# A change to a kernel

A Trainium2 kernel in raw Bass. Each change is traced through the code before it is run; then its result is given, and at the end why.

## The inputs

From the reference program:

~~~python
D_MODEL = 2048
BATCH = 1
SEQ = 256
DEPTH = 1
HEAD_DIM = 128
DIL_GROUPS = ((128, 1), (512, 4), (2048, 16))
HEADS_PER_DIL_GROUP = 4
N_HEADS_A = HEADS_PER_DIL_GROUP * len(DIL_GROUPS)
N_HEADS_B = 4
WIDTH_A = N_HEADS_A * HEAD_DIM
WIDTH_B = N_HEADS_B * HEAD_DIM
A_OUT = HEADS_PER_DIL_GROUP * HEAD_DIM
D_IN = 3 * WIDTH_A + 3 * WIDTH_B + 2 * D_MODEL
D_FF = 5632
CONV_WIDTH = 3
PLE_DIM = 256
BLOCK = 128
RMS_EPS = 1e-6
ALIBI_MAX = 8.0
DEPTH_2 = 2
CTX_LEN = 256
GRID_W = 64
EPS = 1e-6
POOL_WINDOWS = (2, 4, 8, 16)
POOL_W = D_MODEL // 2
POOL_GROUP = POOL_W // len(POOL_WINDOWS)
CONV_W = D_MODEL // 2
CONV_K = 3
EVEN_IN = 2 * POOL_W + 4 * CONV_W
HG_DK = 128
HG_HEADS = D_MODEL // HG_DK
HG_DV = D_MODEL // HG_HEADS
HG_K = HG_HEADS * HG_DK
HG_V = HG_HEADS * HG_DV
ODD_IN = 3 * HG_K + 2 * HG_V
CHUNK = 64
N_EVEN = (DEPTH_2 + 1) // 2
N_ODD = DEPTH_2 // 2
_drawn_inputs = setup_inputs
def setup_inputs(seed=0):
    out = dict(first_inputs(seed))
    for name, value in second_inputs(seed + 1).items():
        if name != "x":
            out[name + "_2"] = value
    return out
def setup_inputs(seed=0):
    import zlib
    import numpy as np
    out = dict(_drawn_inputs(seed))
    spreads = {}
    factors = {'conv_b': 6.645,
     'ctx_2': 4.322,
     'c_ctx_2': 5.385,
     'ada_b_2': 5.484,
     'post_g_2': 4.877,
     'ev_pool_scale_2': 5.483,
     'ev_conv_b_2': 33.071,
     'od_onorm_g_2': 7.424,
     'lb_logits_2': 4.428}
    for name, (base, spread) in spreads.items():
        noise = np.random.default_rng([zlib.crc32(name.encode()), seed]).standard_normal(out[name].shape)
        drawn = base * np.exp(spread * noise) if base else spread * noise
        out[name] = __import__('jax').numpy.asarray(drawn.astype(out[name].dtype))
    for name, factor in factors.items():
        out[name] = (out[name] * factor).astype(out[name].dtype)
    return out
~~~

## The kernel

This version passes the check below. Parts that the changes do not touch are left out, as marked.

~~~python
import numpy as np
import concourse.bass as bass
from concourse import mybir
F32 = mybir.dt.float32
F32R = mybir.dt.float32r
BF16 = mybir.dt.bfloat16
I32 = mybir.dt.int32
ALU = mybir.AluOpType
ACT = mybir.ActivationFunctionType
AX = mybir.AxisListType
D = 2048
T = 256
NT = D // 128
DFF = 5632
NF = DFF // 128
EPS = 1e-6
QS = 1.0 / float(np.sqrt(128.0))
RING, SPLIT, AHEAD = 5, 4, 3
ADA_BATCH = ((0, 0, 12), (1, 0, 11), (1, 11, 12))
ADA_LAG, LATER = 3, 2
FILL_B, FILL_D = 5, 3
RESIDUAL = {"b": 0, "c": 1, "f": 2, "fc": 3, "i": 4}
VEC = {}
def _place():
    at = 0
    for name, n in (("g_mix_pre", 16), ("g_ffn_pre", 16),
                    ("pre0", 16), ("pre1", 16), ("post0", 16), ("post1", 16), ("pscale", 8),
                    ("ecw", 24), ("ecb", 8), ("cw", 264), ("cb", 88), ("onorm", 16),
                    ("lb", 96), ("adab", 96), ("c", 32)):
        VEC[name] = at
        at += n
    return at
NVEC = _place()
CB = {"ident": 0, "tri": 128, "ms": 256, "rst": 128}
NCB = 640
class Chunk:
    pass
class Pair:
    pass
class Group:
    pass
class Plan:
    def __init__(self):
        self.chunks, self.splits, self.by = [], [], {}
        self.sets, self.uses = 0, [0, 0]
        self.rate = self.due = 0.0
        self.units, self.limit, self.products = 0, 0, 0
        self.held, self.later, self.mains = [], [], 0
        self.pool_every = 0
        self.n_lo = {"dve": 0, "pool": 0}
    def chunk(self, src, kt, cols):
        ch = Chunk()
        ch.src, ch.kt, ch.cols, ch.i = src, kt, cols, None
        return ch
    def stream(self, ch, split=False, behind=None):
        ch.c = len(self.chunks)
        ch.slot, ch.landed = ch.c % RING, 16 * (ch.c // RING + 1)
        ch.behind = behind or ch
        if split:
            ch.i = len(self.splits)
            ch.lane = "pool" if self.pool_every and ch.i % self.pool_every == 0 else "dve"
            self.n_lo[ch.lane] += 1
            ch.n_lo = self.n_lo[ch.lane]
            self.splits.append(ch)
            at = self.splits[ch.i - AHEAD].c if ch.i >= AHEAD else 0
            old = self.chunks[ch.c - RING] if ch.c >= RING else None
            ch.place = -1 if ch.i < 2 else max(at, old.behind.c if old and old.i is None else 0)
        self.chunks.append(ch)
    def group(self, name, W, c0, cols, K, N, tm=False, raw=False, part=None, quiet=(), fill=0):
        kt = min(K, 1024 // cols)
        first = part is None or part[0] == 0
        G = Group()
        G.cols, G.K, G.kt, G.N, G.tm, G.raw, G.first = cols, K, kt, N, tm, raw, first
        G.j0, G.j1 = part or (0, K // kt)
        if first:
            G.s = self.sets % 2
            self.sets += 1
            G.use = self.uses[G.s]
            self.uses[G.s] += 1
        else:
            old = self.by[name[:-1]]
            G.s, G.use = old.s, old.use
        G.freed, G.base = G.use + 1, 2 * G.s
        G.chunks, G.after, G.turns, G.fill = [], [], [], []
        for j in range(G.j0, G.j1):
            rows = W[j * kt * 128:(j + 1) * kt * 128, c0:c0 + cols]
            ch = self.chunk(rows.rearrange("(k p) c -> p k c", p=128), kt, cols)
            G.chunks.append(ch)
            self.stream(ch, not raw)
            self.mains += 1
            while self.held and self.held[0][0] <= self.mains:
                for x in self.held.pop(0)[1].chunks:
                    self.stream(x, behind=x.behind)
            if fill and j == 2:
                G.fill = self.ada(fill)
                for u in G.fill:
                    for x in u.chunks:
                        self.stream(x, behind=G.chunks[0])
                    self.count(*u.chunks)
                self.count(*G.chunks)
            elif not fill or j > 2:
                self.count(ch)
            self.due += 0 if j in quiet else self.rate
            G.after.append(self.ada(int(self.due)))
            self.due -= int(self.due)
            for u in G.after[-1]:
                self.count(*u.chunks)
                for x in u.chunks:
                    x.behind = ch
                self.held.append((self.mains + LATER, u))
            G.turns.append([b for c, b in self.later if self.mains >= c])
            self.later = [(c, b) for c, b in self.later if c > self.mains]
        G.done = G.chunks[-1].n
        self.by[name] = G
        return G
    def count(self, *chunks):
        for ch in chunks:
            self.products += 1
            ch.n = self.products
    def ada(self, n):
        made = []
        for _ in range(n):
            if self.units == self.limit:
                break
            u = Pair()
            u.g, u.j = divmod(self.units, 4)
            self.units += 1
            u.batch, (l, m0, m1) = next((b, x) for b, x in enumerate(ADA_BATCH) if u.g < 12 * x[0] + x[2])
            m = u.g - 12 * l
            u.at = m - m0
            u.first, u.last = u.at == u.j == 0, u.j == 3 and m == m1 - 1
            u.chunks = [self.chunk(self.W_ada[l][i * 256:(i + 1) * 256, m * 512:(m + 1) * 512].rearrange(
                "(k p) c -> p k c", p=128), 2, 512) for i in (2 * u.j, 2 * u.j + 1)]
            if u.last and u.batch < 2:
                self.later.append((self.mains + ADA_LAG, u.batch))
            made.append(u)
        return made
    def spread(self, upto, chunks):
        self.limit = upto
        self.rate, self.due = (upto - self.units) / chunks, 0.5
def schedule(A):
    p = Plan()
    p.W_ada = A["ada_w"]
    for g in range(12):
        p.group(f"in{g}", A["w_in"], g * 512, 512, NT, T, tm=g in (6, 7, 8, 11))
    for g in range(8):
        p.group(f"gate{g}", A["w_in"], 6144 + g * 512, 512, NT, T)
    p.pool_every = 3
    for g in range(4):
        p.group(f"ba{g}", A["w_ba"], g * 512, 512, 4, T)
        p.group(f"bb{g}", A["w_bb"], g * 512, 512, 4, T)
    p.pool_every = 0
    p.spread(48, 320)
    for g in range(4):
        p.group(f"out{g}", A["w_out"], g * 512, 512, NT, T, tm=True, quiet=range(4, 8) if g == 3 else ())
    p.spread(48, 281)
    for g in range(11):
        for half in range(2):
            first = g + half == 0
            p.group(f"up{2 * g + half}", A["w_up"], half * DFF + g * 512, 512, NT, T,
                    quiet=range(8) if first else (), fill=FILL_B if first else 0)
    for g in range(4):
        p.group(f"down{g}", A["w_down"], g * 512, 512, NF, T, tm=True)
    assert p.units == p.limit
    for g in range(4):
        p.group(f"ple{g}", A["w_ple_in"], g * 512, 512, 2, T, tm=True, raw=True)
    for g in range(4):
        p.group(f"pg{g}", A["w_ple_gate"], g * 512, 512, NT, T, tm=True)
    p.spread(92, 92)
    W = A["ev_w_in"]
    for j in range(4):
        p.group(f"av{j}", W, 256 * j, 256, NT, 2 * T, tm=True, quiet=() if j else range(4), fill=0 if j else FILL_D)
        if j == 0:
            p.spread(92, 85)
        p.group(f"bx{j}", W, 2048 + 256 * j, 256, NT, 2 * T)
        p.group(f"pw{j}", A["ev_pool_w"][j], 0, 256, 2, 2 * T, raw=True)
        p.group(f"bc{j}", W, 4096 + 256 * j, 256, NT, 2 * T)
        p.group(f"bb_{j}", W, 3072 + 256 * j, 256, NT, 2 * T)
        p.group(f"bg{j}", W, 5120 + 256 * j, 256, NT, 2 * T)
        p.group(f"ag{j}", W, 1024 + 256 * j, 256, NT, 2 * T)
    for g in range(4):
        p.group(f"ev{g}", A["ev_w_out"], g * 512, 512, NT, 2 * T, tm=True).base = 4 * (1 - g % 2)
    assert p.units == p.limit
    p.limit, p.rate = 96, 0.0
    W = A["od_w_in"]
    for j in range(8):
        p.group(f"q{j}", W, 6144 + 256 * j, 256, NT, T, fill=0 if j else 4)
        if j == 0:
            p.group(f"g{j}", W, 8192 + 256 * j, 256, NT, T)
        p.group(f"v{j}", W, 4096 + 256 * j, 256, NT, 2 * T, tm=True)
        p.group(f"zf{j}", W, 256 * j, 256, NT, 2 * T)
        if j > 0:
            p.group(f"g{j}", W, 8192 + 256 * j, 256, NT, T)
        p.group(f"zb{j}", W, 2048 + 256 * j, 256, NT, 2 * T)
    W = A["od_w_out"]
    for g in range(2):
        p.group(f"o{g}", W, g * 512, 512, NT, T, tm=True, part=(0, 7))
    for g in range(2):
        p.group(f"o{g}b", W, g * 512, 512, NT, T, tm=True, part=(7, 8))
    for g in range(2, 4):
        p.group(f"o{g}", W, g * 512, 512, NT, T, tm=True)
    p.places = {}
    for ch in p.splits:
        p.places.setdefault(ch.place, []).append(ch)
    return p
class Norm:
    def __init__(self, m, row, at, blocks, parts):
        S = m.S
        self.blocks, self.parts = blocks, parts
        self.ss = m.SN[:, at:at + blocks * parts].rearrange("p (b j) -> p b j", b=blocks)
        self.rs = m.SN[:, at + blocks * parts:at + blocks * (parts + 1)]
        self.s_sq, self.s_sum = S(row + "_sq"), S(row + "_sum")
        self.s_root, self.s_rs = S(row + "_root"), S(row + "_rs")
        self.n_sq, self.n = m.norms.get(row, (0, 0))
        m.norms[row] = (self.n_sq + blocks * parts, self.n + 1)
class Split:
    def __init__(self, m, row, hi, lo, n):
        S = m.S
        self.hi, self.lo, self.n = hi, lo, n
        self.s_h, self.s_l = S(row + "_h"), S(row + "_l")
        self.n_l = m.rows.get(row, 0)
        m.rows[row] = self.n_l + n
class Turned(Split):
    def __init__(self, m, row, hi, lo, scaled, hn, t):
        super().__init__(m, row, hi, lo, NT)
        S = m.S
        self.s_n, self.s_p = S(row + "_n"), S(row + "_p")
        self.scaled, self.hn, self.t = scaled, hn, t
        self.n_p, self.n_n = m.turns.get(row, (0, 0))
        m.turns[row] = (self.n_p + NT, self.n_n + 4 * scaled)
    def bank(self, m, k):
        return m.PS[4 + k % 2][:, 0:T]
def cut(t, a=None, b=None):
    if a is None:
        return lambda k: t[:, k, :]
    return lambda k: t[:, k, a:b]
class Memory:
    def __init__(self, nc, A):
        self.nc, self.A = nc, A
        self.sems, self.norms, self.rows, self.turns = {}, {}, {}, {}
        S = self.S = self.sem
        self.base = (nc.sbuf_base + 31) // 32 * 32
        self.plan = schedule(A)
        self.PS = [nc.alloc_psum_tensor(f"ps{i}", [128, 512], F32) for i in range(8)]
        at = 0
        self.raw = [self.sb(f"raw_{i}", [128, 1024], F32, at + 4 * i) for i in range(RING)]
        at += 4 * RING
        self.whi = [self.sb(f"whi{i}", [128, 1024], F32R, at + 4 * i) for i in range(SPLIT)]
# ... lines 249 to 263 left out
        self.G = self.sb("G", [128, 128], F32, at + 0.75)
# ... lines 265 to 271 left out
        F = self.F = at + 16
# ... lines 273 to 329 left out
        N = 2 * T
# ... lines 331 to 366 left out
        scratch = nc.dram_tensor("gains", (128, 128), F32)
# ... lines 368 to 371 left out
    def sem(self, name):
        if name not in self.sems:
            self.sems[name] = self.nc.alloc_semaphore(name)
        return self.sems[name]
    def sb(self, name, shape, dt, kb):
        return self.nc.alloc_sbuf_tensor_at(name, shape, dt, offset=self.base + int(round(kb * 1024)))
    def halves(self, name, n, width, kb):
        return (self.sb(name + "h", [128, n, width], F32R, kb),
                self.sb(name + "l", [128, n, width], F32R, kb + n * width / 256))
    def ring(self, tag, kb):
        return [self.sb(f"{tag}{i}", [128, T], F32, kb + i) for i in range(3)]
    def v(self, name, k=0, n=1):
        a = VEC[name] + k
        return self.vec[:, a:a + n]
    def shift(self, l, w, k):
        a = (l * 2 + w) * 48 + k
        return self.M[:, a:a + 1]
    def coef(self, l, what, w, k):
        a = 64 * l + 32 * what + 16 * w + k
        return self.G[:, a:a + 1]
    def gain_row(self, l, w):
        a = 4 * l + 2 + w
        return self.gain_rows[a:a + 1, :]
    def oms(self, d, k):
        return self.LB[:, 32 + 16 * d + k:33 + 16 * d + k]
    def ds(self, n):
        return self.PS[5 + n % 2][:, 128 * (n // 2):128 * (n // 2) + 128]
ORDER = ([4, 5, 6, 7, 0, 1, 2, 3], [7, 6, 5, 4, 3, 2, 1, 0])
class Engine:
    def __init__(self, m, e):
        self.m, self.S, self.e, self.plan = m, m.S, e, m.plan
        self.beside, self.serial, self.made = [], False, -1
    def pump(self):
        for g in self.beside[0:1] if self.serial else list(self.beside):
            if next(g, "end") == "end":
                self.beside.remove(g)
    def finish(self, *gens):
        for g in gens or list(self.beside):
            while g in self.beside:
                h = self.beside[0] if self.serial else g
                if next(h, "end") == "end":
                    self.beside.remove(h)
    def chunks(self, name, prep=None, ahead=0):
        G = self.plan.by[name]
        for j, ch in enumerate(G.chunks):
            if prep is not None:
                prep.upto(min((G.j0 + j + 1) * G.kt - 1 + ahead, G.K - 1))
            self.upto(ch.c)
            self.pump()
            if self.serial and G.N == 512:
                self.pump()
            self.units(G.after[j])
            for b in G.turns[j]:
                self.ada_turn(b)
        return G
    def upto(self, c):
        if c > self.made:
            self.made = c
            self.splits(c)
    def early(self, name):
        self.upto(self.plan.by[name].chunks[0].c)
    def ada_turn(self, b):
        pass
    def units(self, units):
        for u in units:
            self.ada(u)
def sync(m, e):
# ... lines 439 to 442 left out
    for ch in plan.chunks:
        if ch.c >= RING:
            old = plan.chunks[ch.c - RING]
            if old.i is None:
                e.wait_ge(S("mm"), old.n)
            else:
                e.wait_ge(S("lo_" + old.lane), old.n_lo)
        dst = m.raw[ch.slot][:, 0:ch.kt * ch.cols].rearrange("p (k c) -> p k c", k=ch.kt)
        e.dma_start(dst, ch.src).then_inc(S(f"raw{ch.slot}"), 16)
    out = m.A["out"].rearrange("(b p) d -> p b d", p=128)
    for n in range(8):
# ... lines 454 to 457 left out
class Pool(Engine):
    def ada(self, u):
        pass
    def splits(self, c):
        m, S, e = self.m, self.S, self.e
        for ch in self.plan.places.get(c, ()):
            if ch.lane == "pool":
                n = ch.kt * ch.cols
                e.wait_ge(S("hi"), ch.i + 1)
                e.tensor_tensor(m.wlo[ch.i % SPLIT][:, 0:n], m.raw[ch.slot][:, 0:n],
                                m.whi[ch.i % SPLIT][:, 0:n].bitcast(F32), ALU.subtract).then_inc(S("lo_pool"), 1)
def gpsimd(m, e):
    S, A, plan = m.S, m.A, m.plan
    P = Pool(m, e)
    G = plan.by["in11"]
# ... lines 473 to 475 left out
    for g in range(6, 8):
        G = P.chunks(f"gate{g}")
# ... lines 478 to 482 left out
    for g in range(4):
        P.chunks(f"ba{g}")
        G = P.chunks(f"bb{g}")
# ... lines 486 to 491 left out
    G = plan.by["ple3"]
# ... lines 493 to 515 left out
class Operand:
    def __init__(self, hi, lo, sem, at, turn=None):
        self.hi, self.lo, self.sem, self.at, self.seen, self.turn = hi, lo, sem, at, 0, turn
        if turn is not None:
            turn(0)
            turn(1)
    def wait(self, e, k):
        if self.at(k) > self.seen:
            self.seen = self.at(k)
            e.wait_ge(self.sem, self.seen)
            if self.turn is not None and k + 2 < NT:
                self.turn(k + 2)
def made(split):
    return Operand(split.hi, split.lo, split.s_l, lambda k: split.n_l + k + 1)
class Tensor(Engine):
    def splits(self, c):
        pass
    def group(self, name, X, late=None):
        m, S, e = self.m, self.S, self.e
        G = self.plan.by[name]
        width = G.cols if G.tm else G.N
        per = 512 // width
        count = G.N // 128 if G.tm else G.cols // 128
        for j, ch in enumerate(G.chunks):
            if late is not None and (G.j0 + j + 1) * G.kt > late:
                self.finish()
            self.pump()
            n = ch.kt * ch.cols
            if ch.i is None:
                e.wait_ge(S(f"raw{ch.slot}"), ch.landed)
                ws = [m.raw[ch.slot]]
            else:
                e.wait_ge(S("lo_" + ch.lane), ch.n_lo)
                ws = [m.whi[ch.i % SPLIT], m.wlo[ch.i % SPLIT]]
            ws = [w[:, 0:n].rearrange("p (k c) -> p k c", k=ch.kt) for w in ws]
            if j == 0 and G.first and G.use:
                e.wait_ge(S(f"set{G.s}"), G.use)
            for k in range(G.kt):
                kk = (G.j0 + j) * G.kt + k
                if self.serial and G.N == 512 and 2 * k == G.kt:
                    self.pump()
                X.wait(e, kk)
                for i in range(count):
                    first = kk == 0 and i % per == 0
                    c = slice(i * 128, (i + 1) * 128)
                    o = m.PS[G.base + i // per][:, (i % per) * width:(i % per + 1) * width]
                    if G.tm:
                        terms = [(X.hi(kk)[:, c], ws[0][:, k, :])]
                        if not G.raw:
                            terms += [(X.lo(kk)[:, c], ws[0][:, k, :]), (X.hi(kk)[:, c], ws[1][:, k, :])]
                    else:
                        terms = [(ws[0][:, k, c], X.hi(kk))]
                        if not G.raw:
                            terms += [(ws[1][:, k, c], X.hi(kk)), (ws[0][:, k, c], X.lo(kk))]
                    for t, (a, b) in enumerate(terms):
                        last = kk == G.K - 1 and t == len(terms) - 1
                        mm = e.matmul(o, a, b, start=first and t == 0, stop=last, skip_group_check=True)
            mm.then_inc(S("mm"), 1)
            self.units(G.after[j])
            for b in G.turns[j]:
                self.ada_turn(b)
    def ada(self, u):
        m, S, e = self.m, self.S, self.e
        if u.first:
            if u.batch == 0:
                e.wait_ge(S("bankz"), 2)
                e.wait_ge(S("c_silu"), 2)
            elif u.batch == 2:
                G = self.plan.by["ev2"]
                e.wait_ge(S(f"set{G.s}"), G.freed)
        for ch in u.chunks:
            e.wait_ge(S(f"raw{ch.slot}"), ch.landed)
        for i, ch in enumerate(u.chunks):
            W = m.raw[ch.slot][:, :].rearrange("p (k c) -> p k c", k=2)
            for k in range(2):
                r, n = 32 * (2 * i + k), 4 * u.j + 2 * i + k
                if u.batch < 2:
                    rows, X = 24, m.Sw[:, n, 22 - 2 * u.at:46 - 2 * u.at]
                else:
                    rows, X = 2, m.Sv[:, 2 * n:2 * n + 2]
                mm = e.matmul(m.PS[6 + u.batch % 2][r:r + rows, :], X, W[:, k, :],
                              start=u.first, stop=u.last, skip_group_check=True)
            mm.then_inc(S("mm"), 1)
    def fill(self, name):
        for u in self.plan.by[name].fill:
            self.ada(u)
    def ada_turn(self, b):
        m, S, e = self.m, self.S, self.e
        e.wait_ge(S("ada_R"), b + 1)
        for i in range(4):
            t = e.transpose(m.PS[6 + b % 2][:, 128 * i:128 * i + 128], m.R[b][:, 128 * i:128 * i + 128], m.ident)
        t.then_inc(S("ada_tr"), 1)
    def turn(self, X, k, ready=None):
# ... lines 609 to 614 left out
        if X.n_l + k > 1:
            e.wait_ge(X.s_l if X.t is None else X.s_h, X.n_l + k - 1)
        for b in range(2):
            if X.scaled:
# ... lines 619 to 623 left out
    def turned(self, X):
        return Operand(X.hi, X.lo, X.s_l, lambda k: X.n_l + k + 1, lambda k: self.turn(X, k))
    def gains(self, l):
        m, S, e = self.m, self.S, self.e
        e.wait_ge(S("mods"), (1, 3)[l])
        e.transpose(m.PS[4][:, 0:128], m.G[:, :], m.ident).then_inc(S("gt"), 1)
    def attention_a(self):
        m, S, e = self.m, self.S, self.e
        G = self.plan.by["in11"]
# ... lines 633 to 670 left out
    def attention_b(self):
        m, S, e = self.m, self.S, self.e
        tri = m.cst[:, CB["tri"]:CB["tri"] + 128]
        B = m.PS[7]
        G = self.plan.by["in11"]
# ... lines 676 to 700 left out
    def pooling(self, j):
        m, S, e = self.m, self.S, self.e
        G = self.plan.by[f"av{j}"]
# ... lines 704 to 708 left out
        for ct in range(2):
            for w in range(2):
                for tk in range(2):
                    t = e.matmul(m.PS[4 + ct][:, w * 256:w * 256 + 256], m.AV[:, 2 * w + tk, ct * 128:ct * 128 + 128],
                                 m.MM[:, 2 * w + tk, :], start=w == 0 and tk == 0, stop=tk == 1, skip_group_check=True)
        t.then_inc(S("pl_mm"), 1)
        yield
        yield
    def direction(self, j, d):
        m, S, e = self.m, self.S, self.e
        n = 2 * j + d
        PS = m.PS
# ... lines 721 to 726 left out
        def turn(h):
            e.wait_ge(S("kd"), n + 1)
            if h:
                e.wait_ge(S("scm"), 2 * n + 1)
            elif d:
                e.wait_ge(S("scm"), 2 * n)
            elif j:
                e.wait_ge(S("og"), j)
            for i in range(4):
                t = e.transpose(PS[4][:, i * 128:i * 128 + 128], m.hA[:, h, i * 128:i * 128 + 128], m.ident)
            t.then_inc(S("tr"), 1)
        def states(h):
            x = 2 * n + h
            e.wait_ge(S("kdT"), x + 1)
            G = self.plan.by[f"v{j}"]
# ... lines 742 to 757 left out
        def outputs(h):
            x = 2 * n + h
            e.wait_ge(S("ss"), x + 1)
            if d == 0 and h == 0:
                if j:
                    e.wait_ge(S("ot"), j)
                else:
                    e.wait_ge(S("ada_red"), 3)
            for c in range(4):
                r, k = 64 * (c % 2), 256 * h + 128 * (c // 2)
                e.matmul(PS[7][r:r + 64, k:k + 128], m.QD[:, h, c * 64:c * 64 + 64], m.ST[:, h, c, :],
                         start=d == 0 and h == 0 and c < 2, stop=False, skip_group_check=True)
            for i in range(2):
                k = 256 * h + 128 * i
# ... lines 772 to 786 left out
    def readout(self, j):
        m, S, e = self.m, self.S, self.e
        yield
        yield
        yield
        e.wait_ge(S("ot"), j + 1)
        e.wait_ge(S("scm"), 4 * j + 4)
        for i in range(4):
            t = e.transpose(m.PS[4][:, 128 * i:128 * i + 128], m.OT[:, i, :], m.ident)
        t.then_inc(S("otr"), 1)
        yield
def tensor(m, e):
    S, plan = m.S, m.plan
    P = Tensor(m, e)
    e.wait_ge(S("ld_cst"), 16)
    X = P.turned(m.U)
# ... lines 803 to 808 left out
    XA, XB = made(m.YA), made(m.YB)
# ... lines 810 to 812 left out
    X = Operand(cut(m.MIXh), cut(m.MIXl), S("mix_l"), lambda k: k // 4 + 1)
# ... lines 814 to 816 left out
    X = P.turned(m.V)
    for g in range(22):
        P.group(f"up{g}", X)
    X = Operand(cut(m.ACh), cut(m.ACl), S("pr_l"), lambda k: k // 4 + 1)
    for g in range(4):
        P.group(f"down{g}", X)
    X = Operand(cut(m.PF), None, S("ld_pf"), lambda k: 16)
    for g in range(4):
        P.group(f"ple{g}", X)
    def context():
        for _ in range(9):
            yield
        P.gains(0)
        yield
        yield
        yield
        e.wait_ge(S("gt_c"), 1)
        for k in range(NT):
            P.turn(m.XC, k)
            yield
    P.beside = [context()]
    X = P.turned(m.XG)
# ... lines 839 to 844 left out
    X = Operand(cut(m.HCh), cut(m.HCl), X0.sem, X0.at, None)
    X.turn = X0.turn
    for j in range(4):
        P.group(f"av{j}", X)
        g = P.pooling(j)
        P.beside.append(g)
        P.group(f"bx{j}", X)
        P.finish(g)
        P.group(f"pw{j}", Operand(cut(m.PL), None, S("pl_c"), lambda k, j=j: j + 1))
        for name in ("bc", "bb_", "bg", "ag"):
            P.group(f"{name}{j}", X)
    e.wait_ge(S("ada_red"), 2)
    X = made(m.XO)
# ... lines 858 to 861 left out
    XQ = P.turned(m.X1)
    works, reads = [], []
    for j in range(8):
        P.group(f"q{j}", XQ)
        if j == 0:
# ... lines 867 to 870 left out
            XC = P.turned(m.X1c)
            X = Operand(cut(m.HCh), cut(m.HCl), XC.sem, XC.at, None)
# ... lines 873 to 886 left out
    X = Operand(cut(m.OH), cut(m.OL), S("ol"), lambda k: k // 2 + 1)
    for name in ("o0", "o1", "o0b", "o1b", "o2", "o3"):
        P.group(name, X, late=14)
class Halver:
    def __init__(self, X, high, low=None, start=None):
        self.X, self.high, self.low, self.start, self.at, self.begun = X, high, low, start, 0, 0
    def begin(self, k):
        while self.start is not None and self.begun <= min(k, self.X.n - 1):
            self.start(self.begun)
            self.begun += 1
    def upto(self, k):
        while self.at <= min(k, self.X.n - 1):
            self.begin(self.at + 3)
            (self.low or self.high)(self.at)
            self.at += 1
class Scalar(Engine):
    def __init__(self, m, e):
        super().__init__(m, e)
        self.squares, self.place, self.done = 0, [None, None], {}
    def splits(self, c):
        m, S, e = self.m, self.S, self.e
        for ch in self.plan.places.get(c, ()):
            n = ch.kt * ch.cols
            e.wait_ge(S(f"raw{ch.slot}"), ch.landed)
            if ch.i >= SPLIT:
                e.wait_ge(S("mm"), self.plan.splits[ch.i - SPLIT].n)
            e.activation(m.whi[ch.i % SPLIT][:, 0:n], m.raw[ch.slot][:, 0:n], ACT.Copy).then_inc(S("hi"), 1)
    def ada(self, u):
        if u.last:
            self.ada_out(u.batch, u.chunks[1].n)
    def ada_out(self, b, done):
        m, S, e = self.m, self.S, self.e
        e.wait_ge(S("mm"), done)
        if b == 1:
            e.wait_ge(S("gt_st"), 16)
        e.activation(m.R[b][:, :], m.PS[6 + b % 2][:, :], ACT.Copy).then_inc(S("ada_R"), 1)
    def warm(self):
        self.e.activation(self.m.SM[:, 24:25], self.m.ones[:, 0:1], ACT.Sqrt)
    def square(self, nm, b, j, src, junk):
        e, x = self.e, self.squares % 2
        if self.place[x] is not None:
            e.wait_ge(*self.place[x])
        e.activation(junk[:, x, :], src, ACT.Square, accum_out=nm.ss[:, b, j:j + 1]).then_inc(nm.s_sq, 1)
        self.done[nm.s_sq.name] = self.done.get(nm.s_sq.name, 0) + 1
        self.place[x] = (nm.s_sq, self.done[nm.s_sq.name])
        self.squares += 1
    def root(self, nm):
        m, e = self.m, self.e
        e.wait_ge(nm.s_sum, nm.n + 1)
        e.activation(nm.rs, nm.rs, ACT.Sqrt, scale=1.0 / D, bias=m.eps).then_inc(nm.s_root, 1)
    def turned(self, X, coef, shift=None):
        m, e = self.m, self.e
        def high(k):
            e.wait_ge(X.s_p, X.n_p + k + 1)
            if shift is None:
                e.activation(X.hi(k), X.bank(m, k), ACT.Copy, scale=coef(k)).then_inc(X.s_h, 1)
            else:
                if X.n_l + k > 2:
                    e.wait_ge(X.s_l, X.n_l + k - 2)
                e.activation(X.hi(k), X.bank(m, k), ACT.Identity, scale=coef(k), bias=shift(k))
                e.activation(X.t[k % 3][:, :], X.bank(m, k), ACT.Identity, scale=coef(k),
                             bias=shift(k)).then_inc(X.s_h, 1)
        return Halver(X, high)
    def late(self, X, src, ready):
        e = self.e
        def high(k):
            for sem, n in ready(k):
                e.wait_ge(sem, n)
            e.activation(X.hi(k), src(k), ACT.Copy).then_inc(X.s_h, 1)
        return Halver(X, high)
    def bounds(self):
        m, S, e = self.m, self.S, self.e
        e.wait_ge(S("ld_vec"), 16)
        e.activation(m.Sv[:, :], m.v("c", 0, 32), ACT.Sigmoid).then_inc(S("c_sig"), 1)
        e.wait_ge(S("lb_sub"), 1)
        for i in range(3):
            a = e.activation(m.L[i], m.L[i], ACT.Exp)
        a.then_inc(S("lb_exp"), 1)
    def plain(self, G, dst, scale):
        m, S, e = self.m, self.S, self.e
        e.wait_ge(S("mm"), G.done)
        for i in range(2):
            a = e.activation(dst(i), m.PS[G.base + i][:, :], ACT.Copy, scale=scale)
        a.then_inc(S(f"set{G.s}"), 1)
    def rows(self, G, nm, g, Y, junk):
        m, S, e = self.m, self.S, self.e
        e.wait_ge(S("mm"), G.done)
        for b in range(nm.blocks):
            self.square(nm, b, g, m.PS[G.base + b][:, :], junk)
        for b in range(nm.blocks):
            a = e.activation(Y[:, b, 512 * g:512 * g + 512], m.PS[G.base + b][:, :], ACT.Copy)
            a.then_inc(S("yc") if b < nm.blocks - 1 else S(f"set{G.s}"), 1)
    def again(self, nm, name, H, junk, n):
        S, e = self.S, self.e
        j, b = divmod(n, 2)
        e.wait_ge(S("res"), 8 * RESIDUAL[name] + n + 1)
        self.square(nm, b, j, H[:, b, 512 * j:512 * j + 512], junk)
    def gains(self, l, GT):
        m, S, e = self.m, self.S, self.e
        e.wait_ge(S("gt"), l + 1)
        e.activation(GT[:, :], m.PS[4][:, 0:128], ACT.Copy).then_inc(S("gt_c"), 1)
# ... lines 988 to 1019 left out
    def attention_b(self):
        m, S, e = self.m, self.S, self.e
        Z, E = m.Z, m.Eb
# ... lines 1023 to 1041 left out
    def pooling(self, j):
        m, S, e = self.m, self.S, self.e
        yield
        yield
        e.wait_ge(S("pl_mm"), j + 1)
        if j:
            e.wait_ge(S("mm"), self.plan.by[f"pw{j - 1}"].done)
        for ct in range(2):
            a = e.activation(m.PL[:, ct, :], m.PS[4 + ct][:, :], ACT.Copy)
        a.then_inc(S("pl_c"), 1)
        yield
    def direction(self, j, d):
        m, S, e = self.m, self.S, self.e
        n = 2 * j + d
        G = self.plan.by[f"zb{j}" if d else f"zf{j}"]
# ... lines 1057 to 1076 left out
        def turn(h):
            x = 2 * n + h
            e.wait_ge(S("tr"), x + 1)
            e.activation(m.hB[:, h, :], m.PS[4][:, :], ACT.Copy).then_inc(S("kdT"), 1)
# ... lines 1081 to 1111 left out
def scalar(m, e):
    S, plan, PS = m.S, m.plan, m.PS
    P = Scalar(m, e)
# ... lines 1115 to 1125 left out
    U = P.turned(m.U, lambda k: m.v("g_mix_pre", k))
    def into(t, a):
        return lambda i: t[:, a + 2 * i:a + 2 * i + 2, :]
    for g in range(12):
        G = P.chunks(f"in{g}", U, 3)
# ... lines 1131 to 1145 left out
    for g in range(8):
        G = P.chunks(f"gate{g}")
        P.plain(G, into(m.gt, 4 * g), 1.0)
    P.finish()
    YA = P.late(m.YA, cut(m.qa), lambda k: [(S("aa_y"), 8), (S("mm"), G.done)])
    YB = P.late(m.YB, cut(m.qb), lambda k: [(S("ab_y"), 4)])
    YA.upto(3)
    YB.upto(3)
    e.wait_ge(S(f"set{G.s}"), G.freed)
    for g in range(4):
# ... lines 1156 to 1162 left out
    for g in range(4):
        G = P.chunks(f"out{g}")
# ... lines 1165 to 1172 left out
    V = P.turned(m.V, lambda k: m.v("g_ffn_pre", k))
    def product(g):
        e.wait_ge(S("pr_m"), g + 1)
        e.activation(m.ACh[:, 4 * g:4 * g + 4, :], m.cv[:, :, :], ACT.Copy).then_inc(S("pr_h"), 1)
        yield
        yield
    for g in range(11):
        for half, buf in ((0, m.cg), (1, m.cv)):
            G = P.chunks(f"up{2 * g + half}", V, 3)
# ... lines 1182 to 1190 left out
            if half == 0:
                e.wait_ge(S(f"set{G.s}"), G.freed)
                e.activation(m.cg[:, :, :], m.cg[:, :, :], ACT.Gelu_apprx_tanh).then_inc(S("up_g"), 1)
        P.beside.append(product(g))
    P.finish()
    for g in range(4):
        G = P.chunks(f"down{g}")
# ... lines 1198 to 1202 left out
    XG = P.turned(m.XG, lambda k: 1.0)
    for g in range(4):
        P.plain(P.chunks(f"ple{g}"), lambda i, g=g: m.E[:, i, 512 * g:512 * g + 512], 1.0)
    XC = P.turned(m.XC, lambda k: m.coef(0, 0, 1, k), lambda k: m.shift(0, 1, k))
    def context():
# ... lines 1208 to 1224 left out
        for k in range(NT):
            XC.upto(k)
            yield
    def squares(g):
        for b in range(2):
            e.wait_ge(S("ple_h"), 2 * g + b + 1)
            P.square(m.nd, b, g, m.H[:, b, 512 * g:512 * g + 512], m.jc)
        yield
    P.beside = [context()]
    for g in range(4):
        G = P.chunks(f"pg{g}", XG, 2)
# ... lines 1236 to 1243 left out
        if g < 3:
            P.beside.append(squares(g))
    P.warm()
    P.finish()
# ... lines 1248 to 1251 left out
    for j in range(4):
        G = P.chunks(f"av{j}", X0, 2)
# ... lines 1254 to 1259 left out
        pool = P.pooling(j)
        P.beside.append(pool)
        G = P.chunks(f"bx{j}")
        e.wait_ge(S("mm"), G.done)
# ... lines 1264 to 1268 left out
        P.finish(pool)
        P.chunks(f"pw{j}")
        G = P.chunks(f"bc{j}")
        e.wait_ge(S(f"set{G.s}"), G.freed)
# ... lines 1273 to 1279 left out
        for i, name in enumerate(("bg", "ag")):
            G = P.chunks(f"{name}{j}")
            if j == 3 and i == 1:
                XO = P.late(m.XO, cut(m.CC), lambda k, n=G.done: [(S("mm"), n), (S("cc"), 7 if k < 2 else 8)])
                XO.upto(1)
            e.wait_ge(S("mm"), G.done)
            if i:
# ... lines 1287 to 1290 left out
    for g in range(4):
        G = P.chunks(f"ev{g}", XO, 3)
# ... lines 1293 to 1304 left out
    def rest():
        yield
        for n in range(8):
            P.again(m.nh, "fc", m.CX2, m.ji, n)
            if n % 2:
                yield
        P.warm()
        P.root(m.nh)
        P.gains(1, m.GT1)
        yield
    def queries(j):
        G = P.chunks(f"q{j}", X1, 2)
        e.wait_ge(S("mm"), G.done)
        if j:
            e.wait_ge(S("qd"), 2 * j)
        else:
            e.wait_ge(S("ada_tr"), 3)
        e.activation(m.hQ[:, :, :], PS[G.base][:, :], ACT.Copy).then_inc(S(f"set{G.s}"), 1)
    def gates(j):
        G = P.chunks(f"g{j}", X1, 2)
        e.wait_ge(S("mm"), G.done)
        if j:
            e.wait_ge(S("ol"), j)
        e.activation(m.hG[:, :, :], PS[G.base][:, :], ACT.Sigmoid).then_inc(S("gs"), 1)
    def forget(j, d):
        n = 2 * j + d
        G = P.chunks(f"zb{j}" if d else f"zf{j}", X1c, 2)
        P.finish(*works)
        e.wait_ge(S("mm"), G.done)
        if n:
            e.wait_ge(S("tr"), 2 * n)
            e.wait_ge(S("ki"), n)
        for i in range(2):
            e.activation(m.hC[:, i, :], PS[G.base + i][:, :], ACT.Sigmoid, scale=-1.0)
            a = e.activation(m.hA[:, i, :], PS[G.base + i][:, :], ACT.Sigmoid)
        a.then_inc(S(f"set{G.s}"), 1)
    works, reads = [], []
    for j in range(8):
# ... lines 1343 to 1347 left out
        G = P.chunks(f"v{j}", X1c, 2)
# ... lines 1349 to 1365 left out
    for name in ("o0", "o1", "o0b", "o1b", "o2", "o3"):
        if name == "o0b":
            P.finish()
        G = P.chunks(name)
# ... lines 1370 to 1375 left out
class Vector(Engine):
    n_yc = n_yg = 0
    def splits(self, c):
        m, S, e = self.m, self.S, self.e
        for ch in self.plan.places.get(c, ()):
            if ch.lane == "dve":
                n = ch.kt * ch.cols
                e.wait_ge(S("hi"), ch.i + 1)
                e.tensor_tensor(m.wlo[ch.i % SPLIT][:, 0:n], m.raw[ch.slot][:, 0:n],
                                m.whi[ch.i % SPLIT][:, 0:n].bitcast(F32), ALU.subtract).then_inc(S("lo_dve"), 1)
    def ada(self, u):
        pass
# ... lines 1388 to 1402 left out
    def pre(self, l):
        m, S, e = self.m, self.S, self.e
        e.wait_ge(S("ada_M"), l + 1)
        for w in range(2):
            a, g = (l * 2 + w) * 48, 64 * l + 16 * w
            t = e.scalar_tensor_tensor(m.G[:, g:g + 16], m.M[:, a + 16:a + 32], 1.0, m.v(f"pre{l}", 0, 16),
                                       ALU.add, ALU.mult)
        return t
    def post(self, l):
        m = self.m
        for w in range(2):
            a, g = (l * 2 + w) * 48, 64 * l + 16 * w
            t = self.e.tensor_tensor(m.G[:, g + 32:g + 48], m.M[:, a + 32:a + 48], m.v(f"post{l}", 0, 16), ALU.mult)
        return t
    def total(self, nm):
        e = self.e
        e.wait_ge(nm.s_sq, nm.n_sq + nm.blocks * nm.parts)
        e.tensor_reduce(nm.rs, nm.ss, AX.X, ALU.add).then_inc(nm.s_sum, 1)
    def invert(self, nm):
        e = self.e
        e.wait_ge(nm.s_root, nm.n + 1)
        e.reciprocal(nm.rs, nm.rs).then_inc(nm.s_rs, 1)
        e.wait_ge(nm.s_rs, nm.n + 1)
    def turned(self, X, src=None, rs=None, coef=None):
        m, e = self.m, self.e
        def start(k):
            j = k // 4
            if k % 4:
                return
            if X.n_p + 4 * (j - 1) > 0:
                e.wait_ge(X.s_p, X.n_p + 4 * (j - 1))
            for b in range(2):
                t = e.tensor_scalar(X.hn[:, j % 2, b, :], src[:, b, 512 * j:512 * j + 512], rs[:, b:b + 1], None,
                                    ALU.mult)
            t.then_inc(X.s_n, 1)
        def low(k):
            e.wait_ge(X.s_h, X.n_l + k + 1)
            hi = X.hi(k).bitcast(F32)
            if X.t is not None:
                t = e.tensor_tensor(X.lo(k), X.t[k % 3][:, :], hi, ALU.subtract)
            elif coef is not None:
                t = e.scalar_tensor_tensor(X.lo(k), X.bank(m, k), coef(k), hi, ALU.mult, ALU.subtract)
            else:
                t = e.tensor_tensor(X.lo(k), X.bank(m, k), hi, ALU.subtract)
            t.then_inc(X.s_l, 1)
        return Halver(X, None, low=low, start=start if X.scaled else None)
    def gain(self, G, g, Y, gb, blocks):
        S, e = self.S, self.e
        for b in range(blocks):
            if b < blocks - 1:
                self.n_yc += 1
                e.wait_ge(S("yc"), self.n_yc)
            else:
                e.wait_ge(S(f"set{G.s}"), G.freed)
            y = Y[:, b, 512 * g:512 * g + 512]
            self.n_yg += 1
            e.tensor_tensor(y, y, gb(b)[:, 512 * g:512 * g + 512], ALU.mult).then_inc(S("yg"), 1)
    def late(self, X, src):
        e = self.e
        def low(k):
            e.wait_ge(X.s_h, X.n_l + k + 1)
            e.tensor_tensor(X.lo(k), src(k), X.hi(k).bitcast(F32), ALU.subtract).then_inc(X.s_l, 1)
        return Halver(X, None, low=low)
    def residual(self, name, Y, H, rs, n):
        S, e = self.S, self.e
        j, b = divmod(n, 2)
        c = slice(512 * j, 512 * j + 512)
        e.scalar_tensor_tensor(H[:, b, c], Y[:, b, c], rs[:, b:b + 1], H[:, b, c], ALU.mult,
                               ALU.add).then_inc(S("res"), 1)
    def bounds(self):
# ... lines 1473 to 1476 left out
        L = m.L
# ... lines 1478 to 1483 left out
        e.tensor_copy(m.Sw[:, :, 22:24], m.Sv[:, :].rearrange("p (k w) -> p k w", w=2)).then_inc(S("c_silu"), 1)
        e.tensor_tensor(x, L[0], L[1], ALU.max).then_inc(S("lb_max"), 1)
        e.wait_ge(S("lb_max"), 1)
        e.tensor_tensor(x, x, L[2], ALU.max).then_inc(S("lb_max"), 1)
        e.wait_ge(S("lb_max"), 2)
        for i in range(3):
# ... lines 1490 to 1501 left out
    def attention_a(self):
        m, S, e = self.m, self.S, self.e
        st, Sx = m.SM, m.Sx
        for n in range(8):
# ... lines 1506 to 1523 left out
            e.wait_ge(S("aa_b"), n + 1)
            e.tensor_reduce(st[:, 0:1], Sx[:, :, 0:nk], AX.XY, ALU.max).then_inc(S("aa_x"), 1)
            e.wait_ge(S("aa_x"), n + 1)
            e.tensor_scalar(st[:, 1:2], st[:, 0:1], -1.0, None, ALU.mult).then_inc(S("aa_m"), 1)
# ... lines 1528 to 1538 left out
    def attention_b(self):
        m, S, e = self.m, self.S, self.e
        Z, E, R = m.Z, m.Eb, m.Rb
        ms = m.cst[:, CB["ms"]:CB["ms"] + 384]
        for h in range(4):
# ... lines 1544 to 1550 left out
            e.wait_ge(S("ab_l"), h + 1)
            e.scalar_tensor_tensor(R[:, :], Z[:, :], 0.0, E[:, :], ALU.max, ALU.add).then_inc(S("ab_p"), 1)
            e.wait_ge(S("ab_p"), h + 1)
            e.tensor_tensor(Z[:, :], Z[:, :], R[:, :], ALU.subtract).then_inc(S("ab_t"), 1)
# ... lines 1555 to 1568 left out
    def direction(self, j, d):
        m, S, e = self.m, self.S, self.e
        n = 2 * j + d
        A, B, C = m.hA, m.hB, m.hC
# ... lines 1573 to 1591 left out
        G = self.plan.by[f"q{j}"]
# ... lines 1593 to 1633 left out
    def readout(self, j):
# ... lines 1635 to 1643 left out
        G = self.plan.by[f"g{j}"]
# ... lines 1645 to 1653 left out
def vector(m, e):
    S, plan, PS = m.S, m.plan, m.PS
    P = Vector(m, e)
# ... lines 1657 to 1663 left out
    U = P.turned(m.U, m.H, m.na.rs, lambda k: m.v("g_mix_pre", k))
# ... lines 1665 to 1673 left out
    for g in range(8):
        G = P.chunks(f"gate{g}")
# ... lines 1676 to 1680 left out
    e.wait_ge(S("mm"), G.done)
    P.late(m.YA, cut(m.qa)).upto(3)
    P.late(m.YB, cut(m.qb)).upto(3)
    for g in range(4):
        G = P.chunks(f"ba{g}")
# ... lines 1686 to 1701 left out
    def rows(name, nm, g, Y, gb, blocks=2):
        G = P.chunks(name)
        if g == 3:
            P.total(nm)
        P.gain(G, g, Y, gb, blocks)
        return G
    def residuals(name, Y, H, rs):
        e.wait_ge(S("yg"), P.n_yg)
        for n in range(8):
            P.residual(name, Y, H, rs, n)
# ... lines 1712 to 1718 left out
    V = P.turned(m.V, m.H, m.nb2.rs, lambda k: m.v("g_ffn_pre", k))
    def product(g):
        e.tensor_tensor(m.cv[:, :, :], m.cg[:, :, :], m.cv[:, :, :], ALU.mult).then_inc(S("pr_m"), 1)
        yield
        e.wait_ge(S("pr_h"), g + 1)
        e.tensor_tensor(m.ACl[:, 4 * g:4 * g + 4, :], m.cv[:, :, :], m.ACh[:, 4 * g:4 * g + 4, :].bitcast(F32),
                        ALU.subtract).then_inc(S("pr_l"), 1)
        yield
    for g in range(11):
        for half, buf in ((0, m.cg), (1, m.cv)):
            G = P.chunks(f"up{2 * g + half}", V, 3)
# ... lines 1730 to 1742 left out
        e.wait_ge(S(f"set{G.s}"), G.freed)
        P.beside.append(product(g))
    P.finish()
    for g in range(4):
# ... lines 1747 to 1756 left out
    XG = P.turned(m.XG)
    XC = P.turned(m.XC, m.CX, m.ne.rs)
    def context():
# ... lines 1760 to 1769 left out
        for k in range(NT):
            XC.upto(k)
            yield
    P.beside = [context()]
    for g in range(4):
        G = P.chunks(f"pg{g}", XG, 2)
# ... lines 1776 to 1789 left out
    for j in range(4):
        P.chunks(f"av{j}", X0, 2)
        pooled = iter((None, None, None))
        P.beside.append(pooled)
        Gx = P.chunks(f"bx{j}")
        P.finish(pooled)
        G = P.chunks(f"pw{j}")
# ... lines 1797 to 1803 left out
        G = P.chunks(f"bc{j}")
# ... lines 1805 to 1823 left out
        G = P.chunks(f"bb_{j}")
# ... lines 1825 to 1829 left out
        for i, (name, dst, src) in enumerate((("bg", 8 + 2 * j, m.T3), ("ag", 2 * j, m.MX))):
            G = P.chunks(f"{name}{j}")
            if j == 3 and i == 1:
                XO = P.late(m.XO, cut(m.CC))
                XO.upto(1)
            e.wait_ge(S("sg"), 2 * j + i + 1)
            for x in range(2):
# ... lines 1837 to 1846 left out
    for g in range(4):
        G = P.chunks(f"ev{g}", XO, 3)
# ... lines 1849 to 1860 left out
    def rest():
        e.wait_ge(S("ld_cx"), 32)
        for n in range(8):
            P.residual("fc", m.Y0[:, 2:4, :], m.CX2, m.nf.rs[:, 2:4], n)
            if n % 2:
                yield
        P.total(m.nh)
        yield
        P.invert(m.nh)
        yield
    def gates(j):
        G = P.chunks(f"g{j}")
        e.wait_ge(S("gs"), j + 1)
        e.tensor_tensor(m.hG[:, :, :], PS[G.base][:, :], m.hG[:, :, :], ALU.mult).then_inc(S(f"set{G.s}"), 1)
# ... lines 1875 to 1913 left out
        def _(e):
            sync(m, e)
        @block.scalar
        def _(e):
            scalar(m, e)
        @block.vector
        def _(e):
            vector(m, e)
        @block.tensor
        def _(e):
            tensor(m, e)
        @block.gpsimd
        def _(e):
            gpsimd(m, e)
# ... lines 1928 to 1949 left out
    def mean(n, w):
        t = np.arange(n)
        lo, hi = np.maximum(t - w // 2, 0), np.minimum(t + w // 2 - 1, n - 1)
        m = (t[None, :] >= lo[:, None]) & (t[None, :] <= hi[:, None])
        return m / (hi - lo + 1)[:, None]
# ... lines 1955 to 1961 left out
def kernel(**inputs):
# ... lines 1963 to 1965 left out
    def col(v):
        v = v.reshape(-1, 128) if v.ndim == 1 else v.reshape(v.shape[0] * (v.shape[1] // 128), 128)
        return v.T
# ... lines 1969 to 1974 left out
    arrays = {
# ... lines 1976 to 1980 left out
        "w_ple_gate": a["w_ple_gate"][0], "ada_w": a["ada_w_2"], "ev_w_in": a["ev_w_in_2"][0],
        "ev_pool_w": a["ev_pool_w_2"][0], "ev_w_out": a["ev_w_out_2"][0], "od_w_in": a["od_w_in_2"][0],
        "od_w_out": a["od_w_out_2"][0],
    }
# ... lines 1985 to 1987 left out
    A = {n: nc.dram_tensor(f"in_{n}", v.shape, mybir.dt.from_np(v.dtype), kind="ExternalInput").ap()
         for n, v in arrays.items()}
    A["out"] = nc.dram_tensor("out_0", (T, D), F32, kind="ExternalOutput").ap()
# ... lines 1991 to 1994 left out
~~~

## The check

Each version is built for the chip and then run in the instruction-level simulator with its race detector on. The run must end, and the outputs must be finite and agree with the reference within bounds. A version can fail by a data race, a semaphore race, a deadlock, NaN or inf, wrong values, a read of memory that it has not written, or a refusal by the build. The simulator fills memory that was never written with NaN and refuses most reads of bytes that still belong to an earlier tile.

## Change 1, to the kernel above

~~~diff
--- before.py
+++ after.py
@@ -17,7 +17,7 @@
 QS = 1.0 / float(np.sqrt(128.0))
 RING, SPLIT, AHEAD = 5, 4, 3
 ADA_BATCH = ((0, 0, 12), (1, 0, 11), (1, 11, 12))
-ADA_LAG, LATER = 3, 2
+ADA_LAG = 3
 FILL_B, FILL_D = 5, 3
 RESIDUAL = {"b": 0, "c": 1, "f": 2, "fc": 3, "i": 4}
 VEC = {}
@@ -55,7 +55,7 @@
     def stream(self, ch, split=False, behind=None):
         ch.c = len(self.chunks)
         ch.slot, ch.landed = ch.c % RING, 16 * (ch.c // RING + 1)
-        ch.behind = behind or ch
+        ch.behind = ch.c + 1 if behind is None else behind
         if split:
             ch.i = len(self.splits)
             ch.lane = "pool" if self.pool_every and ch.i % self.pool_every == 0 else "dve"
@@ -64,7 +64,7 @@
             self.splits.append(ch)
             at = self.splits[ch.i - AHEAD].c if ch.i >= AHEAD else 0
             old = self.chunks[ch.c - RING] if ch.c >= RING else None
-            ch.place = -1 if ch.i < 2 else max(at, old.behind.c if old and old.i is None else 0)
+            ch.place = -1 if ch.i < 2 else max(at, old.behind if old and old.i is None else 0)
         self.chunks.append(ch)
     def group(self, name, W, c0, cols, K, N, tm=False, raw=False, part=None, quiet=(), fill=0):
         kt = min(K, 1024 // cols)
@@ -95,7 +95,7 @@
                 G.fill = self.ada(fill)
                 for u in G.fill:
                     for x in u.chunks:
-                        self.stream(x, behind=G.chunks[0])
+                        self.stream(x, behind=G.chunks[0].c)
                     self.count(*u.chunks)
                 self.count(*G.chunks)
             elif not fill or j > 2:
@@ -106,8 +106,12 @@
             for u in G.after[-1]:
                 self.count(*u.chunks)
                 for x in u.chunks:
-                    x.behind = ch
-                self.held.append((self.mains + LATER, u))
+                    x.behind = ch.c
+                if self.lag:
+                    self.held.append((self.mains + self.lag, u))
+                else:
+                    for x in u.chunks:
+                        self.stream(x, behind=ch.c)
             G.turns.append([b for c, b in self.later if self.mains >= c])
             self.later = [(c, b) for c, b in self.later if c > self.mains]
         G.done = G.chunks[-1].n
@@ -135,8 +139,8 @@
                 self.later.append((self.mains + ADA_LAG, u.batch))
             made.append(u)
         return made
-    def spread(self, upto, chunks):
-        self.limit = upto
+    def spread(self, upto, chunks, lag):
+        self.limit, self.lag = upto, lag
         self.rate, self.due = (upto - self.units) / chunks, 0.5
 def schedule(A):
     p = Plan()
@@ -150,10 +154,10 @@
         p.group(f"ba{g}", A["w_ba"], g * 512, 512, 4, T)
         p.group(f"bb{g}", A["w_bb"], g * 512, 512, 4, T)
     p.pool_every = 0
-    p.spread(48, 320)
+    p.spread(48, 320, 2)
     for g in range(4):
         p.group(f"out{g}", A["w_out"], g * 512, 512, NT, T, tm=True, quiet=range(4, 8) if g == 3 else ())
-    p.spread(48, 281)
+    p.spread(48, 281, 2)
     for g in range(11):
         for half in range(2):
             first = g + half == 0
@@ -166,14 +170,14 @@
         p.group(f"ple{g}", A["w_ple_in"], g * 512, 512, 2, T, tm=True, raw=True)
     for g in range(4):
         p.group(f"pg{g}", A["w_ple_gate"], g * 512, 512, NT, T, tm=True)
-    p.spread(92, 92)
+    p.spread(92, 92, 0)
     W = A["ev_w_in"]
     for j in range(4):
         p.group(f"av{j}", W, 256 * j, 256, NT, 2 * T, tm=True, quiet=() if j else range(4), fill=0 if j else FILL_D)
         if j == 0:
-            p.spread(92, 85)
+            p.spread(92, 85, 0)
         p.group(f"bx{j}", W, 2048 + 256 * j, 256, NT, 2 * T)
-        p.group(f"pw{j}", A["ev_pool_w"][j], 0, 256, 2, 2 * T, raw=True)
+        p.group(f"pw{j}", A["ev_pool_w"][j], 0, 256, 2, 2 * T, raw=True, quiet=(0,))
         p.group(f"bc{j}", W, 4096 + 256 * j, 256, NT, 2 * T)
         p.group(f"bb_{j}", W, 3072 + 256 * j, 256, NT, 2 * T)
         p.group(f"bg{j}", W, 5120 + 256 * j, 256, NT, 2 * T)
~~~

### Trace

1. The diff, hunk by hunk.
- Hunk 1: `LATER` is removed; `ADA_LAG` stays 3.
- Hunk 2: `ch.behind` becomes an index. The default is `ch.c + 1`; before, it was the chunk itself, index `ch.c`. It feeds `ch.place`.
- Hunk 3: `ch.place` reads `old.behind` in place of `old.behind.c`. It touches where `splits` is issued (`raw{slot}`, `hi`, `lo_dve`, `mm`).
- Hunk 4: fill chunks get `behind=G.chunks[0].c`, the same number as before.
- Hunk 5: ada units are held for `self.lag` mains, or streamed at once when the lag is 0. It touches ring slots, `landed` and `place`.
- Hunk 6: `spread` stores `self.lag`.
- Hunk 7: lag 2 for `out`, `up`, `down`.
- Hunk 8: lag 0 for `av` through `ev`; `pw{j}` gets `quiet=(0,)`, so it adds nothing to `due`.

2. Is `self.lag` read before it is set? It is read only inside `for u in G.after[-1]`. Before the first `spread`, `rate` and `due` are 0.0, so `ada(0)` returns an empty list. The first `spread(48, 320, 2)` sets it ahead of any unit.

3. Does `assert p.units == p.limit` before `p.limit, p.rate = 96, 0.0` still hold? For `cols` 256, `kt` is 4, so a K=16 group has 4 chunks; `pw` has 1; `ev` has 8. The first assert leaves 48 units. `av0` fills 3, giving 51, all four chunks quiet. `spread(92, 85, 0)` sets rate 41/85 and due 0.5. Counting chunks with `pw` quiet: j=0 has five groups, 20; j=1 to 3 have 24 each, 72. That is 92 before `ev`. Unit k is made at the first n with 0.5 + 41n/85 ≥ k. Unit 41 needs n ≥ 83.96, so n = 84. Counted chunks 69 to 92 belong to j=3: `av3` 69-72, `bx3` 73-76, `bc3` 77-80, `bb_3` 81-84. The last unit falls on the final chunk of `bb_3`, and the assert holds. Its `later` entry fires three mains on, in `bg3`, before `e.wait_ge(S("ada_red"), 2)` on TensorE.

4. Which chunks feel the new default `ch.c + 1`? Only chunks with `old.i is None` and no `behind` given: `ple0` to `ple3` and `pw{j}`. Each `ple` has `kt` 2 and one chunk, at P to P+3. `pg0` chunks are P+4 onward.
- P+5: `old` is P, `behind` P+1; `at` is the last-but-one split's predecessor, a `down3` chunk, so place is P+1.
- P+6: P+2. P+7: max(P+4, P+3) = P+4. P+8: max(P+5, P+4) = P+5.
The places are main chunks, so `upto(ch.c)` visits them provided the engine walks those groups. ScalarE does, `P.chunks(f"ple{g}")`. The `Vector` walk over `ple` is in left-out lines; places P and P+1 were in use before, now P+1 and P+2.

5. Does the later place close a cycle at `ple`? The DMA of P+5 waits `e.wait_ge(S("mm"), old.n)` for `ple0`. ScalarE issues that split in `chunks("ple1")`, after `plain` of `ple0`. TensorE's `ple0` needs `raw` of P, raised by SP's DMA, and a `set` release from `down2`, which is earlier on ScalarE. For P+6, `ple1` needs the release from `down3`, also issued earlier. Neither wait points forward.

6. Is `pw.c + 1` a main chunk? With lag 0 a unit made at `pw` would stream at `pw.c + 1`, a place that `upto` never visits. `quiet=(0,)` adds 0 and `due` is below 1 after each subtraction, so `int(self.due)` is 0 there. `held` is empty by then: the last lag-2 unit comes inside `down3` and is popped two mains later. So `pw.c + 1` is the first chunk of `bc{j}`, walked by ScalarE and VectorE. Apart from the `ple` places of step 4 and the -1 of the first two splits, every other place is `at` (a split's `c`) or an ada `behind` (a main's `c`).

7. Lag 0, run by hand on `bx0`. After chunk n, `due` crosses at n = 2, 4, 6, 8, ... while 41n/85 + 0.5 ≥ n/2, which holds to n = 28; then the odd n from 31 to 55 (15.45 at 31; 14.97 at 30, 14.49 at 29, 14.006 at 28), and the even n again from 58. Units are never on adjacent counted chunks, since the rate is under 0.5. With `bx0` chunks B0 to B3 and B0 at c = z: B0 z, B1 z+1, a z+2, z+3, B2 z+4, B3 z+5, a z+6, z+7, `pw0` z+8, C0 z+9, C1 z+10, a z+11, z+12, C2 z+13, C3 z+14. Stream order now equals TensorE's order: `mm.then_inc`, then `self.units(G.after[j])`. `count` runs in the same order, so the `mm` values match.

8. Places in that run.
- C0: `old` B2, a split; `at` B1, place z+1. Its DMA waits `lo` of B2, whose place is no later than B0's predecessor's; but SP issues in order, so `pw0` (z+8) goes first and waits `mm` of the ada chunk z+3, and z+7 waits `mm` of z+2.
Question: can ScalarE, blocked on C0's landing at place B1, hold up the ada unit behind B1? `chunks` calls `upto(B1.c)` first. TensorE needs `lo` of B0 and B1, placed three splits earlier, then `raw` of z+2 and z+3. z+6 waits `lo` of B1. All of that was issued earlier on ScalarE and VectorE. The `whi` wait for C0 is `splits[i-4].n`, B0. TensorE's B0 needs `set` from the group two back and `X`, which were needed at this place before too. The unit behind B1 runs and C0 lands.

9. A unit after the last chunk before the next group. C1 (z+10): `old` B3, `at` B2, place z+4; SP predecessors wait at most on z+3's `mm`. C2 (z+13): `old` is `pw0`, place max(B3, z+9) = C0. Its predecessors z+11 and z+12 wait `mm` of z+6, z+7 (behind B3), and it waits `mm` of `pw0`. At `upto(C0)` ScalarE has passed `P.finish(pool)`, so `pl_c` is raised and `pw0` can run, given its `set` release from `av{j}`'s set user, issued in the earlier part of the trip. Had C2 kept place `pw.c`, `finish(pool)` would also lie behind it.

10. General bound for lag 0. A split at c waits, through SP, on chunks c-5 and older. An ada chunk at c-5 or earlier has `behind` main m. If `old` is that chunk, place ≥ m by hunk 3. If it is at c-6 with a split at c-5, its main is older than `at`. If `pw` lies at c-6 or c-7: C3 (z+14) has `at` C0, past `pw0`. With no unit near: B3, pw, C0, C1, C2, C3, G0 puts G0 at pw+5, `at` C1. With a unit after C0: pw, C0, a, a, C1, C2: C2 at pw+5, place C0; C1 at pw+4 waits only on B3 and older. No split depends on a TensorE chunk later than its own place.

11. `u.first` for batch 1 and the last unit. Unit 48 is in the `av0` fill, unchanged. `u.last` sits behind `bb_3`'s final chunk L: ScalarE runs `ada_out` waiting `mm` of `u.chunks[1].n`. Those chunks are L+1, L+2, whose DMAs wait on L-4, L-3, already consumed. `gt_st` is raised in left-out lines. Batch 2 is a fill in `q0`, with `due` below 1 and rate 0.

12. Slot reuse. Each DMA into `raw[slot]` waits `mm` at `old.n` or `lo_` at `old.n_lo` for the chunk five back, computed from the new order. `whi`/`wlo` reuse waits `mm` at `splits[ch.i - SPLIT].n`, untouched. `landed` follows `c // RING`, with one DMA per slot semaphore in flight. Apart from the ring slots, no operand, shape, bank or allocation changes.

13. The deciding remainder (VectorE's waits between `bx`, `pw`, `bc`; `ada_turn`; `sync`'s head) is left out and not guessed at.

14. Weighing. No certain fault was found. The only possible one is a deadlock from the moved places, and each printed dependency points backwards. The riskiest new access is ScalarE's `e.wait_ge(S(f"raw{ch.slot}"), ch.landed)` for the split five behind `pw{j}`; it is closed by `ch.behind = ch.c + 1` together with `quiet=(0,)`, which put it on `bc{j}`'s first chunk. The forecast is a pass.

Verdict before the run: it passes the check (chance of passing: 77 in 100).

### Result

The version passed the check. It also gave the right result on a Trainium2 chip.

## Why change 1 passed

A near version deadlocked:

~~~text
DeadlockException: Deadlock detected!
simulate(): machine quiescent with 8 timeline(s) still parked — deadlock:
  Core 0: DVE waits for ACT, ACT waits for DVE.
  Core 0: DVE is stuck at I-8221 (TensorTensor, kernel.py:1388): hi (Sem129) is 517 and must be >= 518. ACT I-4591 (Activation, kernel.py:917) would add 1, but comes 3 instructions after I-4587, where ACT is stuck; 273 more instructions would add to it.
  Core 0: ACT is stuck at I-4587 (Activation, kernel.py:1281): set1 (Sem134) is 34 and must be >= 35. DVE I-8225 (TensorTensor, kernel.py:1812) would add 1, but comes 3 instructions after I-8221, where DVE is stuck; 36 more instructions would add to it.
[cut]
~~~

From that version to this one:

~~~diff
--- before.py
+++ after.py
@@ -112,5 +112,5 @@
                 else:
                     for x in u.chunks:
-                        self.stream(x, behind=ch.c + 1)
+                        self.stream(x, behind=ch.c)
             G.turns.append([b for c, b in self.later if self.mains >= c])
             self.later = [(c, b) for c, b in self.later if c > self.mains]
~~~

The deciding rule comes from the code: in the printed lines `upto` is called only with the indices of group chunks, and `splits` looks up `self.plan.places.get(c, ())` for that exact `c`. A split placed on an ada chunk's index is never issued. With lag 0 a unit's chunks stream directly behind their main, so `self.stream(x, behind=ch.c)` keeps the place on the main, while `ch.c + 1` is the first ada chunk.

Counted from the code, 504 splits precede `av0`, so `bc0` holds 512 to 515 and `bb_0` holds 516 to 519. With units behind the second and fourth chunks of `bc0` and the second chunk of `bb_0`, splits 516 and 518 each sit five behind an ada chunk, and their `at` is that unit's main. In the near version both get an unvisited place. ScalarE copies 0 to 515 and 517, which matches "hi (Sem129) is 517", while VectorE waits `ch.i + 1` = 518 for split 517 (I-8221). The next copy, likely split 519 (I-4591), is issued in `bb_0`, behind ScalarE's wait for `set1` at 35 (I-4587). That is `G.freed` of `bc0`, which VectorE raises only after I-8221.

The default `ch.c + 1` also stands in the passing version. There it reaches only `ple` and `pw` chunks, each followed by a group chunk; `quiet=(0,)` ensures that for `pw`.

The trace in hindsight. Step 6 decided it: every place but the -1 of the first two splits must be an index that `upto` visits, and an ada `behind` is a main's `c`. Step 14 ranked the `pw` default as riskiest and left out the lag-0 `behind=ch.c`, where the near version broke.

Step 10 is false at "its main is older than `at`": for C0 (z+9) the ada chunk at z+3 has main B1, which equals `at`. Step 8 had already closed that case. The last sentence of step 10 is also too strong: C0, placed at z+1, waits through SP on `mm` of z+2 and z+3, the ada chunks behind its place. This is safe because TensorE runs that unit directly after B1. In step 8, B2's place is z-1, the index of B0's predecessor itself, which is later than that chunk's own place, the first chunk of `av0`; it still lies ahead of B0.

Steps 4, 5, 9 and 11 rested on left-out lines (VectorE's walk over `ple`, the `set` releases, `gt_st`). The pass settles those doubts, and those of step 13.

To carry over. When a change moves where chunks enter a streamed order or alters the index that places deferred work, check that every computed place is an index the issuing engines actually visit. Here two skipped splits, 516 and 518, left the counted semaphore `hi` one short of VectorE's wait and closed a cycle between ScalarE and VectorE.
